# A change to a kernel

A Trainium2 kernel in raw Bass. Each change is traced through the code before it is run; then its result is given, and at the end why.

## The inputs

From the reference program:

~~~python
D_MODEL = 2048
BATCH = 1
SEQ = 512
DEPTH = 1
HG_WIDTH = 1024
HG_HEADS = 8
HG_HEAD_DIM = HG_WIDTH // HG_HEADS
HG_CHUNK = 32
RW_WIDTH = 1024
RW_HEAD_DIM = 64
RW_HEADS = RW_WIDTH // RW_HEAD_DIM
RW_DECAY_LORA = 64
RW_AAA_LORA = 64
RW_MV_LORA = 32
RW_GATE_LORA = 160
RW_SHIFT_WIDTH = 3 * RW_WIDTH + RW_DECAY_LORA + RW_AAA_LORA + RW_GATE_LORA
IN_WIDTH = 4 * HG_WIDTH + RW_SHIFT_WIDTH + 2 * D_MODEL
IN_SPLITS = (HG_WIDTH, 2 * HG_WIDTH, 3 * HG_WIDTH, 4 * HG_WIDTH,
             4 * HG_WIDTH + RW_SHIFT_WIDTH, 4 * HG_WIDTH + RW_SHIFT_WIDTH + D_MODEL)
RW_SPLITS = (RW_WIDTH, 2 * RW_WIDTH, 3 * RW_WIDTH, 3 * RW_WIDTH + RW_DECAY_LORA,
             3 * RW_WIDTH + RW_DECAY_LORA + RW_AAA_LORA)
N_GROUPS = 4
EXPERTS_PER_GROUP = 8
N_EXPERTS = N_GROUPS * EXPERTS_PER_GROUP
TOP_K_IN_GROUP = 2
D_EXPERT = 512
DISPATCH_BLOCK = 128
NORM_EPS = 1e-6
RW_GN_EPS = 64e-5
kernel_name = 'hybrid_hgrn2_rwkv7_hier_moe'
~~~

The reference program's inputs, by name, type and shape:

~~~text
x: float32 [1, 512, 2048]
norm_mix_w: float32 [1, 2048]
w_in: float32 [1, 2048, 11552]
hgrn_lb_raw: float32 [1, 1024]
hgrn_onorm_w: float32 [1, 128]
rw_mu: float32 [1, 3360]
rw_w0: float32 [1, 1024]
rw_w_up: float32 [1, 64, 1024]
rw_a0: float32 [1, 1024]
rw_a_up: float32 [1, 64, 1024]
rw_g_up: float32 [1, 160, 1024]
rw_k_k: float32 [1, 1024]
rw_k_a: float32 [1, 1024]
rw_r_k: float32 [1, 16, 64]
rw_ln_w: float32 [1, 1024]
rw_ln_b: float32 [1, 1024]
rw_v0: float32 [0, 1024]
rw_v_down: float32 [0, 1024, 32]
rw_v_up: float32 [0, 32, 1024]
w_branch_hg: float32 [1, 1024, 2048]
w_branch_rw: float32 [1, 1024, 2048]
w_out: float32 [1, 2048, 2048]
norm_ffn_w: float32 [1, 2048]
router_group_w: float32 [1, 2048, 4]
router_group_b: float32 [1, 4]
router_expert_w: float32 [1, 2048, 32]
router_expert_b: float32 [1, 32]
expert_w_gate: float32 [1, 32, 2048, 512]
expert_w_up: float32 [1, 32, 2048, 512]
expert_w_down: float32 [1, 32, 512, 2048]
final_norm_w: float32 [2048]
~~~

## The kernel

This version passes the check below. Parts that the changes do not touch are left out, as marked.

~~~python
from contextlib import ExitStack
import numpy as np
import concourse.bass as bass
from concourse import mybir
ALU = mybir.AluOpType
ACT = mybir.ActivationFunctionType
F32 = mybir.dt.float32
F32R = mybir.dt.float32r
BF16 = mybir.dt.bfloat16
I32 = mybir.dt.int32
U32 = mybir.dt.uint32
AX_X = mybir.AxisListType.X
P = 128
D = 2048
T = 512
# ... lines 16 to 18 left out
HEADS = WIDTH // P
HG_CHUNK = 32
RW_CHUNK = 64
# ... lines 22 to 37 left out
CONST = {n: i for i, n in enumerate(
# ... lines 39 to 66 left out
class Memory:
    def __init__(self, nc, ctx):
        self.nc, self.ctx, self.sems = nc, ctx, []
# ... lines 70 to 74 left out
    def sb(self, name, shape, dt=F32):
        return self.ctx.enter_context(self.nc.sbuf_tensor(name, shape, dt))
    def shared(self, *tiles):
        views = []
        for tile in tiles[:-1]:
            with ExitStack() as short:
                views.append(short.enter_context(self.nc.sbuf_tensor(*tile)))
        return views + [self.ctx.enter_context(self.nc.sbuf_tensor(*tiles[-1]))]
    def psum(self, name, shape, dt=F32):
        return self.ctx.enter_context(self.nc.psum_tensor(name, shape, dt))
    def sem(self, *names):
        s = [self.nc.alloc_semaphore(n) for n in names]
        self.sems += s
        return s[0] if len(s) == 1 else s
class Order:
    def __init__(self, eng, sem, base=0):
        self.eng, self.sem, self.base, self.n = eng, sem, base, 0
    def done(self, ins):
        self.n += 1
        ins.then_inc(self.sem, 1)
    def wait(self):
        self.eng.wait_ge(self.sem, self.base + self.n)
# ... lines 97 to 108 left out
def make_ring(mem, tag, sems, inner=(KT, P), depth=2):
    return {
        "raw": [mem.sb(f"{tag}_raw{s}", [P, *inner]) for s in range(depth)],
        "hi": [mem.sb(f"{tag}_hi{s}", [P, *inner], F32R) for s in range(depth)],
        "lo": [mem.sb(f"{tag}_lo{s}", [P, *inner], F32R) for s in range(depth)],
# ... lines 114 to 118 left out
def ring_load(sp, ring, slot, m, src):
    wait_apart(sp, ring["passed"], ring["lo_done"], m + 1)
    sp.dma_start(ring["raw"][slot][:], src).then_inc(ring["raw_in"][slot], 16)
def ring_hi(act, ring, slot, m, turn):
    act.wait_ge(ring["raw_in"][slot], 16 * turn + 16)
    act.wait_ge(ring["unit_done"], m + 1)
    act.activation(ring["hi"][slot][:], ring["raw"][slot][:], ACT.Copy).then_inc(ring["hi_done"], 1)
def ring_lo(dve, ring, slot, m):
    dve.wait_ge(ring["hi_done"], m + 1)
    dve.tensor_tensor(ring["lo"][slot][:], ring["raw"][slot][:], ring["hi"][slot][:].bitcast(F32),
                      ALU.subtract).then_inc(ring["lo_done"], 1)
# ... lines 130 to 135 left out
def phase_norm(nc, io, keep):
    with ExitStack() as ctx:
        mem = Memory(nc, ctx)
        x_sb = mem.sb("x_sb", [P, TT, D])
        sq = mem.sb("x_square", [P, D])
        rows = mem.sb("param_rows", [P, P])
        var, rstd, tmp = mem.sb("x_var", [P, TT]), mem.sb("x_rstd", [P, TT]), mem.sb("x_rstd_tmp", [P, TT])
# ... lines 143 to 155 left out
        def _(sp):
# ... lines 157 to 160 left out
            sp.dma_start(keep["const"][:, 0:1, :], io["square_constants"][:, 0:1, :]).then_inc(const_in, 16)
# ... lines 162 to 171 left out
            for first, src, n in lists:
                sp.dma_start(rows[first:first + n, :], src).then_inc(rows_in, 16)
# ... lines 174 to 178 left out
        def _(act):
# ... lines 180 to 182 left out
            for t in range(TT):
# ... lines 184 to 188 left out
                act.activation(tmp[:, t:t + 1], rstd[:, t:t + 1], ACT.Sqrt).then_inc(sq_done, 1)
            act.wait_ge(ring["raw_in"][0], 16)
            act.activation(ring["hi"][0][:], ring["raw"][0][:], ACT.Copy).then_inc(ring["hi_done"], 1)
            act.wait_ge(par_done, 1)
            for k in range(KT):
                act.wait_ge(turned, (TT - 1) * min(BANKS, KT) + k + 1 if k < BANKS else TT * k + TT)
                w = keep["par"][:, ROWS["norm_mix"][0] + k:ROWS["norm_mix"][0] + k + 1]
                act.activation(keep["xn_hi"][:, k, :], tr[k % BANKS][:], ACT.Copy, scale=w).then_inc(hi_done, 1)
            act.wait_ge(ring["raw_in"][1], 16)
            act.activation(ring["hi"][1][:], ring["raw"][1][:], ACT.Copy).then_inc(ring["hi_done"], 1)
        @block.vector
        def _(dve):
# ... lines 201 to 224 left out
            for k in range(KT):
                dve.wait_ge(hi_done, k + 1)
                w = keep["par"][:, ROWS["norm_mix"][0] + k:ROWS["norm_mix"][0] + k + 1]
                dve.scalar_tensor_tensor(keep["xn_lo"][:, k, :], tr[k % BANKS][:], w, keep["xn_hi"][:, k, :].bitcast(F32),
                                         ALU.mult, ALU.subtract).then_inc(lo_done, 1)
# ... lines 230 to 232 left out
        def _(pool):
            pool.wait_ge(ring["hi_done"], 1)
            pool.tensor_tensor(ring["lo"][0][:], ring["raw"][0][:], ring["hi"][0][:].bitcast(F32),
                               ALU.subtract).then_inc(ring["lo_done"], 1)
# ... lines 237 to 266 left out
def store_split(pool, io, y, row, split, count, stored):
    pool.tensor_copy(y[:, 1, :], y[:, 0, :].bitcast(F32)).then_inc(split, 1)
    wait_apart(pool, io["pool_waits"], split, count + 1)
    pool.tensor_tensor(y[:, 0, :], y[:, 0, :].bitcast(F32), y[:, 1, :].bitcast(F32), ALU.subtract).then_inc(split, 1)
    wait_apart(pool, io["pool_waits"], split, count + 2)
    pool.dma_start(io["y_split"][bass.ds(row, 1)].rearrange("a p c t -> p (a c) t"), y[:].bitcast(F32)).then_inc(stored, 16)
# ... lines 273 to 291 left out
def phase_hgrn(nc, io, keep, block, sems):
# ... lines 293 to 295 left out
    ACT_STEPS = 1
    w_in = k_tiles(io["w_in"][0])
    with ExitStack() as ctx:
        mem = Memory(nc, ctx)
        ring, z, z_read = keep["ring"], keep["z"], keep["z_read"]
        tr = [mem.psum(f"hg_tr{b}", [P, T]) for b in range(2)]
        sc, o_ps, u_ps, mn_ps = (mem.psum(n, [P, T]) for n in ("hg_sc", "hg_o", "hg_u", "hg_mn"))
        tmp_f, tmp_q, f_sb, k_sb, logf, cum, dm, dl, q_sb = (
# ... lines 304 to 310 stand in the diff
        v_tok, k_tok, scores = (mem.sb("hg_" + n, [P, TT, P]) for n in ("v_tok", "k_tok", "scores"))
        state = mem.sb("hg_state", [P, TT, P])
        o_sq, rs = mem.sb("hg_o_sq", [P, T]), mem.sb("hg_rs", [P, T])
# ... lines 314 to 320 left out
            "q_sigmoid", "qk_ready", "hg_turned", "v_tok_ready", "k_tok_ready")
        scores_done, scores_ready, update_done, state_ready = sems.sem(
# ... lines 323 to 329 stand in the diff
        chunks = lambda a, n: a[:].rearrange("p (c t) -> p c t", t=n)
        def columns(i, u):
# ... lines 332 to 368 left out
        def _(act):
            act.sem_inc(z_read[0], 1)
            act.wait_ge(const_ready, 2)
            def head(i, last):
# ... lines 373 to 379 left out
                for u in range(4 if last else UNITS):
# ... lines 381 to 384 left out
                    elif u == 1:
# ... lines 386 to 398 left out
                        act.activation(e_last[:], dl[:], ACT.Exp).then_inc(exps_ready, 1)
                    elif u == 2:
                        ring_used(act, ring, m + u)
                        act.activation(v_t[:], z[0][:], ACT.Copy).then_inc(z_read[0], 1)
                    elif u == 3:
                        act.wait_ge(turned, 2 * i + 1)
                        act.activation(v_tok[:], tr[0][:].rearrange("p (a b) -> p a b", b=P),
                                       ACT.Copy).then_inc(v_tok_ready, 1)
# ... lines 407 to 414 left out
                act.wait_ge(mean_done, i + 1)
                order.done(act.activation(rs[:], mn_ps[:], ACT.Ln, bias=eps[:], scale=1.0 / P))
# ... lines 417 to 419 left out
                    split(UNITS + 1)
                assert order.n == ACT_STEPS, order.n
# ... lines 422 to 427 stand in the diff
        @block.vector
# ... lines 429 to 434 stand in the diff
            STEPS = 3
            def head(i, last):
# ... lines 437 to 447 left out
                order.done(dve.tensor_tensor_scan(cum[:], reset[:], logf[:], 0.0, ALU.mult, ALU.add))
# ... lines 449 to 453 left out
                dve.tensor_tensor(chunks(dl, P), c[:, :, P - 1:P].to_broadcast([P, TT, P]), c,
                                  ALU.subtract).then_inc(decays_ready, 1)
# ... lines 456 to 461 left out
                for qk, e, n in ((qk_pair, e_pair, PAIR), (qk_half, e_half, P)):
                    for src, side in ((k_sb, slice(0, n // 2)), (q_sb, slice(n // 2, n))):
                        dve.tensor_tensor(chunks(qk, n)[:, :, side], chunks(src, n)[:, :, side], chunks(e, n)[:, :, side], ALU.mult)
                dve.tensor_tensor(k_last[:], k_sb[:], e_last[:], ALU.mult).then_inc(qk_ready, 1)
# ... lines 466 to 477 left out
                                             ALU.add).then_inc(state_ready, 1)
# ... lines 479 to 484 stand in the diff
                dve.wait_ge(y_free, i + 1)
                on = keep["par"][:, ROWS["onorm"][0]:ROWS["onorm"][0] + 1]
                dve.scalar_tensor_tensor(y[:, 0, :].bitcast(F32), o_sq[:], on, o_gate[:], ALU.mult, ALU.mult).then_inc(y_ready, 1)
# ... lines 488 to 494 left out
        def _(pe):
            pe.sem_inc(ring["unit_done"], 2)
            ident = keep["const"][:, CONST["ident"], :]
            def head(i, last):
                m = UNITS * i
                units = 4 if last else UNITS
                def dense(u, n):
                    if n == 0:
                        ring_ready(pe, ring, m + u)
                        pe.wait_ge(z_read[u % 2], UNITS // 2 * i + u // 2 + 1)
                    mm = dense_pass(pe, z[u % 2][:], ring, u % 2, keep["xn_hi"], keep["xn_lo"], n)
                    if n == PASSES * KT - 1:
                        mm.then_inc(ring["unit_done"], 1)
# ... lines 508 to 547 left out
                for t in range(1, TT):
                    pe.wait_ge(state_ready, (TT - 1) * i + t)
                    mm = pe.matmul(o_ps[:, tile(t)], state[:, t - 1, :], q_cum[:, tile(t)], start=False, stop=True,
# ... lines 551 to 558 stand in the diff
            with pe.Fori(0, HEADS - 1) as i:
                head(i, False)
            head(HEADS - 1, True)
def rwkv_early(mem, sems):
    early = {
        "zc": [mem.sb(f"rw_zc{u}", [P, T + 1]) for u in range(3)],
        "low": [mem.sb(f"rw_low{u}", [P, T]) for u in range(3)],
        "cum": mem.sb("rw_cum", [P, T]),
# ... lines 567 to 569 left out
    for n in ("w_wa", "w_g1", "w_g2"):
        early[n] = mem.sb("rw_" + n, [P, P])
    return early
def phase_rwkv(nc, io, keep, block, sems, early):
    PAIRS = HEADS
    N_CHUNKS = T // RW_CHUNK
# ... lines 576 to 580 left out
    BASE = (HEADS - 1) * (4 + HG_GATES) + 4
    TURN = BASE // 2
# ... lines 583 to 589 stand in the diff
        ring, z, z_read = keep["ring"], keep["z"], keep["z_read"]
        twin = [mem.psum(f"rw_b{b}", [P, 2, T]) for b in range(3)]
        zc, low, cum, reset, eps, const_ready, w_wa, w_g1, w_g2 = (early[n] for n in (
            "zc", "low", "cum", "reset", "eps", "const_ready", "w_wa", "w_g1", "w_g2"))
        r, k, v, g, e_a, kk, sq, lw, cum_x, dl, e_cum, e_neg, kh, ba = (
            mem.sb("rw_" + n, [P, T]) for n in (
                "r", "k", "v", "g", "e_a", "kk", "sq", "lw", "cum_x", "dl", "e_cum", "e_neg", "kh", "ba"))
        bonus = k
# ... lines 598 to 604 stand in the diff
        FOR_A, FOR_R, KB_TOK = range(3)
        a_tok = mem.sb("rw_a_tok", [P, QUADS, P])
        tm = mem.sb("rw_tm", [P, 2, QUADS, RW_CHUNK])
        carry = mem.sb("rw_carry", [P, N_CHUNKS, P])
        x_mat = mem.sb("rw_x_mat", [P, QUADS, 2, RW_CHUNK])
        x_tr = mem.sb("rw_x_tr", [P, QUADS, P])
        state = tm[:].rearrange("p i q t -> p (i q) t")
        g_last = mem.sb("rw_g_last", [P, N_CHUNKS])
        cols, one_ka, mus = mem.sb("rw_cols", [P, 7, 1]), mem.sb("rw_one_ka", [P, 1, 1]), mem.sb("rw_mus", [P, 3, 1])
# ... lines 614 to 619 stand in the diff
        of_chunk = lambda a: a[:].rearrange("p (q i) k -> p i q k", i=2)
        products_of = lambda b, j: b[:].rearrange("p i (q j t) -> p i q j t", j=2, t=RW_CHUNK)[:, :, :, j, :]
        dve_o, act_o, low_copied, low_ready = sems.sem("rw_dve_o", "rw_act_o", "low_copied", "low_ready")
        lora_in, lora_done, mixed = sems.sem("lora_in", "lora_done", "rw_mixed")
        w_a_ready, g_ready, kk_ready, kk_sq, kk_sum, kk_max, kk_rs = sems.sem(
            "w_a_ready", "g_ready", "kk_ready", "kk_sq", "kk_sum", "kk_max", "kk_rs")
        decays_ready, exps_ready, operands_ready = sems.sem("rw_decays_ready", "rw_exps_ready", "operands_ready")
        tok_done, tok_by_act, tok_by_dve, mats_done, mats_ready = sems.sem(
# ... lines 628 to 636 stand in the diff
        y_ready, y_stored, y_free, y_split = sems.sem("rw_y_ready", "rw_y_stored", "rw_y_free", "rw_y_split")
        last_hi, last_y = sems.sem("rw_last_y_hi", "rw_last_y")
        gate_stored, gate_free = sems.sem("rw_gate_stored", "rw_gate_free")
        BEFORE = BASE + FIRST + UNITS * (PAIRS - 1) + LAST_UNITS
        keep.update(ring_before=BEFORE, rw_gate_stored=gate_stored, rw_gates=16 * (HG_GATES * (PAIRS - 1) + LAST_UNITS),
                    rw_last_y=last_y, rw_y_stored=y_stored)
# ... lines 643 to 698 left out
        def _(act):
            act.sem_inc(y_rs, 1)
            act.wait_ge(const_ready, 2)
            def copy_out(m, u, slot):
                ring_used(act, ring, BASE + m)
                act.activation(zc[u][:, 1:T + 1], z[slot][:], ACT.Copy).then_inc(z_read[slot], 1)
# ... lines 705 to 724 left out
            def pair(p, q, half, last):
                order = Order(act, act_o, ACT_STEPS * p)
# ... lines 727 to 730 left out
                def read_out(u):
                    g = u - first_gate
                    if g < 0:
                        copy_out(m + u, u, (q + u) % 2)
                    else:
# ... lines 736 to 746 stand in the diff
                act.activation(g[:], twin[1][:, 0, :], ACT.Copy).then_inc(g_ready, 1)
                act.wait_ge(kk_max, p + 1)
                order.done(act.activation(sq[:], sq[:], ACT.Ln))
                order.wait()
                act.activation(sq[:], sq[:], ACT.Exp, scale=-0.5).then_inc(kk_rs, 1)
                act.wait_ge(decays_ready, p + 1)
                act.wait_ge(gate_free, p + 1)
                act.activation(e_neg[:], cum[:], ACT.Exp, scale=DECAY)
                act.activation(e_cum[:], cum[:], ACT.Exp, scale=-DECAY)
                act.activation(g_last[:], chunked(cum)[:, :, RW_CHUNK - 1], ACT.Exp, scale=-DECAY)
                act.activation(cum_x[:], cum_x[:], ACT.Exp, scale=-DECAY)
                act.activation(dl[:], dl[:], ACT.Exp, scale=-DECAY).then_inc(exps_ready, 1)
                act.wait_ge(tok_done, 3 * p + 1)
                for i, rows in enumerate(halves):
                    act.activation(vu[rows, i:N_CHUNKS:2, :], twin[2][rows, 0, :].rearrange("p (q f) -> p q f", f=P),
                                   ACT.Copy).then_inc(tok_by_act, 1)
                act.wait_ge(tok_done, 3 * p + 2)
                act.activation(a_tok[:], twin[2][:, 1, :].rearrange("p (q f) -> p q f", f=P), ACT.Copy).then_inc(tok_by_act, 1)
# ... lines 765 to 768 left out
                for lv in range(len(LEVELS)):
                    act.wait_ge(xtr_done, 5 * p + lv + 1)
                    act.activation(x_tr[:], twin[0][:, 0, :].rearrange("p (q s) -> p q s", s=P), ACT.Copy).then_inc(x_ready, 1)
                    if lv == 0 and not last:
# ... lines 773 to 793 stand in the diff
                    split(5)
                read_out(3)
# ... lines 796 to 798 left out
                for h, rows in enumerate(halves):
                    act.activation(y_sb[rows, :], twin[2][rows, h, :], ACT.Copy).then_inc(y_copied, 1)
                act.wait_ge(y_centered, p + 1)
                act.activation(sq[:], y_mid[:], ACT.Square).then_inc(y_sq, 1)
# ... lines 803 to 815 left out
        def _(dve):
            const = lambda n, half: keep["const"][:, CONST[n], RW_CHUNK * half:RW_CHUNK * half + RW_CHUNK]
# ... lines 818 to 826 left out
            def low_mix(u, slot, count):
                dve.wait_ge(z_read[slot], count)
                dve.tensor_tensor(y_sb[:], zc[u][:, 0:T], zc[u][:, 1:T + 1], ALU.subtract).then_inc(mixed, 1)
                dve.wait_ge(mixed, u + 1)
# ... lines 831 to 841 left out
            def pair(p, q, half, last):
# ... lines 843 to 847 left out
                order.done(dve.tensor_copy(mus[:], at_pair(keep["par"], 0, 3)))
                order.done(dve.tensor_copy(cols[:], at_pair(keep["par"], ROWS["w0"][0], 7)))
                order.done(dve.tensor_copy(one_ka[:], at_pair(keep["one_ka"], 0, 1)))
                order.wait()
# ... lines 852 to 867 stand in the diff
                order.done(tt(cum_x[:], cum[:], lw[:], ALU.subtract))
                cum_c = chunked(cum)
                tt(chunked(dl), cum_c[:, :, RW_CHUNK - 1:RW_CHUNK].to_broadcast([P, N_CHUNKS, RW_CHUNK]), cum_c,
                   ALU.subtract).then_inc(decays_ready, 1)
                dve.wait_ge(kk_sum, p + 1)
                dve.tensor_scalar(sq[:], twin[1][:, 1, :], 1e-12, None, ALU.max).then_inc(kk_max, 1)
# ... lines 874 to 878 left out
                order.done(dve.scalar_tensor_tensor(bonus[:], r[:], cols[:, R_K, :], kh[:], ALU.mult, ALU.mult))
                dve.wait_ge(kk_rs, p + 1)
                order.done(tt(kk[:], kk[:], sq[:], ALU.mult))
# ... lines 882 to 892 left out
                tt(kb[:, :, 1:3, :], quads(ba), quads(e_neg), ALU.mult).then_inc(operands_ready, 1)
                order.done(tt(kbd[:, :, 0:4:3, :], quads(kh), quads(dl), ALU.mult))
                order.wait()
                tt(kbd[:, :, 1:3, :], quads(ba), quads(dl), ALU.mult).then_inc(operands_ready, 1)
# ... lines 897 to 908 left out
                tt(every, every, eight(ident64, RW_CHUNK), ALU.add).then_inc(xm_ready, 1)
                for lv in range(len(LEVELS)):
                    dve.wait_ge(t_done, 5 * p + lv + 1)
                    tt(tm[:], head_major(twin[1]), pairs_of(steps[lv]), ALU.mult).then_inc(t_ready, 1)
                    dve.wait_ge(xmul_done, 5 * p + lv + 1)
# ... lines 914 to 929 stand in the diff
                    if h == 0:
                        dve.wait_ge(tail_by_act, ACT_TAIL * p + 4)
                    tt(r_at[halves[h]], r_at[halves[h]], products_of(twin[0], 0)[halves[h]], ALU.add).then_inc(tail_by_dve, 1)
                dve.wait_ge(s_done, (N_CHUNKS - 1) * p + 1)
                dve.tensor_copy(state[:, 1, :], twin[1][:, 1, 0:HALF]).then_inc(s_ready, 1)
                for c in range(1, N_CHUNKS - 1):
                    dve.wait_ge(s_done, (N_CHUNKS - 1) * p + c + 1)
                    dve.wait_ge(s_ready, (N_CHUNKS - 1) * p + c)
                    dve.scalar_tensor_tensor(state[:, c + 1, :], state[:, c, :], g_last[:, c:c + 1],
                                             twin[1][:, 1, HALF * c:HALF * c + HALF], ALU.mult, ALU.add).then_inc(s_ready, 1)
                split(5)
                dve.wait_ge(bonus_sum, p + 1)
                order.done(tt(bonus[:], twin[1][:, 0, :], v[:], ALU.mult))
                dve.wait_ge(mean_done, p + 1)
# ... lines 944 to 949 left out
                order.done(tt(y_mid[:], y_mid[:], bonus[:], ALU.add))
# ... lines 951 to 953 left out
                if last:
# ... lines 955 to 958 left out
                    dve.wait_ge(last_hi, 1)
                    tt(keep["y_lo"][:, KT - 1, :], y_f, y_hi.bitcast(F32), ALU.subtract).then_inc(last_y, 1)
                assert order.n == DVE_STEPS, order.n
            dve.wait_ge(keep["hg_gate_free"], HG_GATES * HEADS)
            dve.wait_ge(keep["hg_y_free"], HEADS + 1)
            dve.memset(carry[:], 0.0).then_inc(carry_zeroed, 1)
            dve.wait_ge(carry_zeroed, 1)
            dve.wait_ge(z_read[0], TURN + 4)
            dve.wait_ge(z_read[1], TURN + 4)
            with dve.Fori(0, PAIRS // 2 - 1) as j:
# ... lines 969 to 972 left out
        @block.tensor
# ... lines 974 to 979 stand in the diff
                pe.wait_ge(z_read[slot], TURN + count)
# ... lines 981 to 986 left out
            def pair(p, q, half, last):
# ... lines 988 to 994 left out
                def dense(count):
                    own = min(count, max(total - at_n[0], 0))
                    if last:
                        hg_after = count - own
                    for _ in range(own):
                        u, n = at_n[0] // (PASSES * KT), at_n[0] % (PASSES * KT)
                        slot = (q + u) % 2
                        if n == 0:
                            ring_ready(pe, ring, unit0 + u)
                            pe.wait_ge(z_read[slot], TURN + UNITS * half + (FIRST + UNITS * q + u) // 2 + 1)
                        mm = dense_pass(pe, z[slot][:], ring, slot, keep["xn_hi"], keep["xn_lo"], n)
                        if n == PASSES * KT - 1:
                            mm.then_inc(ring["unit_done"], 1)
                        if last and u == LAST_UNITS - 1 and n == HG_HALF - 1:
                            mm.then_inc(keep["xn_half_used"], 1)
                        at_n[0] += 1
                    if last and hg_after:
                        hg_half(hg_after)
# ... lines 1013 to 1015 left out
                pe.matmul(twin[0][:, 0, :], w_wa[0:HALF, :], low[0][0:HALF, :], start=True, stop=True).then_inc(lora_done, 1)
# ... lines 1017 to 1026 stand in the diff
                    mm = pe.transpose(twin[2][:, 0, P * q4:P * q4 + P], v[:, P * q4:P * q4 + P], ident)
                mm.then_inc(tok_done, 1)
                for q4 in range(QUADS):
                    mm = pe.transpose(twin[2][:, 1, P * q4:P * q4 + P], lw[:, P * q4:P * q4 + P], ident)
                mm.then_inc(tok_done, 1)
                chunk_rows = lambda a, c: a[:, c // 2, 2 * (c % 2):2 * (c % 2) + 2, :]
                for c in range(N_CHUNKS):
                    mm = pe.transpose(twin[0][:, c // 4, P * (c % 4):P * (c % 4) + P], chunk_rows(kbd, c), ident)
                mm.then_inc(tok_done, 1)
                dense(8)
# ... lines 1037 to 1053 left out
                for lv in range(len(LEVELS)):
                    pe.wait_ge(xm_ready, 6 * p + lv + 1)
# ... lines 1056 to 1065 left out
                    dense(at_level[lv])
                    wait_apart(pe, keep["pe_waits"], t_ready, 5 * p + lv + 1)
                    wait_apart(pe, keep["pe_waits"], x_ready, 5 * p + lv + 1)
                    for c in range(N_CHUNKS):
                        q4, m = c // 2, 1 - c % 2
                        for h, rows in enumerate(halves):
                            mm = pe.matmul(twin[2][halves[m], h, quad(c)], x_tr[rows, q4, RW_CHUNK * m:RW_CHUNK * m + RW_CHUNK],
                                           tm[rows, m, q4, :], start=True, stop=True, skip_group_check=True)
                    mm.then_inc(xmul_done, 1)
                    dense(at_level[lv] if lv < len(LEVELS) - 1 else 0)
                head = lambda h: slice(HALF * h, HALF * h + HALF)
                of_q = lambda c, h: slice(P * (c // 2) + HALF * h, P * (c // 2) + HALF * h + HALF)
                for c in range(N_CHUNKS):
                    i, rows = c % 2, halves[c % 2]
# ... lines 1080 to 1086 stand in the diff
                    for c in range(N_CHUNKS):
# ... lines 1088 to 1094 stand in the diff
                for c in range(N_CHUNKS):
                    q4, m = c // 2, 1 - c % 2
# ... lines 1097 to 1103 stand in the diff
                                       start=(c == 0), stop=(c == 0), skip_group_check=True)
                mm.then_inc(s_done, 1)
                for c in range(N_CHUNKS):
                    for h, rows in enumerate(halves):
                        pe.matmul(twin[2][rows, h, RW_CHUNK * c:RW_CHUNK * c + RW_CHUNK], vu[:, c, head(h)], gs[:, h, c, FOR_R, :],
                                  start=(c == 0), stop=(c == 0), skip_group_check=True)
                dense(2)
                wait_apart(pe, keep["pe_waits"], tail_by_act, ACT_TAIL * p + 4)
                wait_apart(pe, keep["pe_waits"], tail_by_dve, DVE_TAIL * p + 4)
                for c in range(1, N_CHUNKS - 1):
                    pe.wait_ge(s_ready, (N_CHUNKS - 1) * p + c)
                    pe.matmul(twin[1][:, 1, HALF * c:HALF * c + HALF], carry[:, c, :], state[:, c, :], start=False, stop=True,
                              skip_group_check=True).then_inc(s_done, 1)
                    dense(3)
                wait_apart(pe, keep["pe_waits"], tail_by_dve, DVE_TAIL * p + 6)
                wait_apart(pe, keep["pe_waits"], s_ready, (N_CHUNKS - 1) * (p + 1))
                for c in range(1, N_CHUNKS):
                    for h, rows in enumerate(halves):
# ... lines 1122 to 1128 stand in the diff
                dense(12)
                pe.wait_ge(y_sq, p + 1)
                pe.matmul(twin[0][:, 1, :], block64, sq[:], start=True, stop=True).then_inc(var_done, 1)
                dense(total)
# ... lines 1133 to 1139 left out
def merge_hi(act, keep, f):
# ... lines 1141 to 1144 left out
    act.activation(ring["hi"][slot][:], ring["raw"][slot][:], ACT.Copy).then_inc(ring["hi_done"], 1)
# ... lines 1146 to 1154 left out
def phase_merge(nc, io, keep, block, sems):
# ... lines 1156 to 1160 left out
    with ExitStack() as ctx:
        mem = Memory(nc, ctx)
# ... lines 1163 to 1170 left out
        parts, sum_ready, sum_hi, sum_lo = sems.sem("mg_parts", "sum_ready", "sum_hi", "sum_lo")
# ... lines 1172 to 1175 left out
        keep.update(branch_parts=parts, h_squares_done=squares, h_ready=h_ready)
# ... lines 1177 to 1180 left out
        def _(sp):
# ... lines 1182 to 1192 left out
            def load_gates(f, q):
                src = io["gate"].rearrange("(b f) p t -> f p b t", b=2)[bass.ds(f, 1)].rearrange("a p b t -> p (a b) t")
                sp.dma_start(gates[q][:], src).then_inc(gates_in[q], 16)
# ... lines 1196 to 1200 left out
            for dst, part in ((y_hi, 1), (y_lo, 0)):
                sp.dma_start(dst[:, 0:half, :].bitcast(F32), rows(0, half, part)).then_inc(y_in[0], 16)
            sp.wait_ge(ring["unit_done"], BEFORE + 2)
            sp.wait_ge(keep["rw_y_stored"], 16 * (HEADS - 1))
            for dst, part in ((y_hi, 1), (y_lo, 0)):
                sp.dma_start(dst[:, half:KT - 1, :].bitcast(F32), rows(half, KT - 1, part)).then_inc(y_in[1], 16)
# ... lines 1207 to 1235 left out
        def _(act):
            def hi(f, slot, turn):
                act.wait_ge(ring["raw_in"][slot], 16 * ((BEFORE + 1 - slot) // 2) + 32 * turn + 32)
                act.wait_ge(ring["unit_done"], BEFORE + f + 1)
                act.activation(ring["hi"][slot][:], ring["raw"][slot][:], ACT.Copy).then_inc(ring["hi_done"], 1)
            with act.Fori(0, half) as j:
                for q in range(2):
# ... lines 1243 to 1245 left out
                    act.activation(one(m_hi, f), merged[:], ACT.Copy).then_inc(sum_hi, 1)
# ... lines 1247 to 1257 left out
        def _(dve):
            dve.wait_ge(keep["rw_gate_stored"], keep["rw_gates"])
            with dve.Fori(0, half) as j:
                for q in range(2):
# ... lines 1262 to 1270 left out
                    dve.tensor_tensor(one(m_lo, f), merged[:], one(m_hi, f).bitcast(F32), ALU.subtract).then_inc(sum_lo, 1)
# ... lines 1272 to 1285 left out
        def _(pe):
# ... lines 1287 to 1303 left out
            for j in range(N_OUT):
                out = banks[j % 2]
                for kq in range(4):
                    f = KT + 4 * j + kq
                    if j == 0:
                        pe.wait_ge(sum_lo, 4 * kq + 4)
                    ring_ready(pe, ring, BEFORE + f)
                    w_h, w_l = tile4(ring["hi"][merge_slot(f)]), tile4(ring["lo"][merge_slot(f)])
# ... lines 1312 to 1334 left out
def load_down(sp, io, keep, e, n):
    src = io["expert_w_down"][0][e, P * n:P * (n + 1), :].rearrange("a p c -> (a p) c")
    sp.dma_start(keep["w_down"][n][:], src).then_inc(keep["down_in"][n], 16)
def route_loads(sp, io, keep):
# ... lines 1339 to 1344 left out
    sp.dma_start(pre["places"], io["square_constants"][:, len(CONST), :]).then_inc(router_in, 16)
# ... lines 1346 to 1379 left out
def moe_words():
    class Count:
        def __init__(self):
            self.words = 0
        def sb(self, name, shape, dt=F32):
            self.words += -(-int(np.prod(shape[1:])) // 32) * 32
            return np.empty(shape, np.uint8)
        def shared(self, *tiles):
            return [np.empty(t[1], np.uint8) for t in tiles[:-1]] + [self.sb(*tiles[-1])]
# ... lines 1389 to 1413 left out
def phase_route(nc, io, keep, block, mem, sems):
# ... lines 1415 to 1435 left out
    keep.update(rs_slot=rs_slot, rs_table=rs_table, wt_table=wt_table, tok_f=tok_f)
# ... lines 1437 to 1440 left out
        keep[key] = [[keep[key][0], mem.sb(f"ex_{key}0b", [P, 4, D_EXPERT])], [keep[key][1], second(n)]] + [[w, w] for w in keep[key][2:]]
    var, rstd, tmp = (mem.sb("h_" + n, [P, TT]) for n in ("var", "rstd", "rstd_tmp"))
# ... lines 1443 to 1478 left out
    after = lambda eng, name: eng.wait_ge(dve_o, at[name])
# ... lines 1480 to 1500 left out
        order = Order(dve, dve_o)
        tt, ts, stt = dve.tensor_tensor, dve.tensor_scalar, dve.scalar_tensor_tensor
# ... lines 1503 to 1606 left out
        order = keep["route_order"]
        tt, ts, stt = dve.tensor_tensor, dve.tensor_scalar, dve.scalar_tensor_tensor
# ... lines 1609 to 1654 left out
        order = keep["route_order"]
# ... lines 1656 to 1666 left out
    def _(act):
        def copy(k):
# ... lines 1669 to 1671 left out
            act.activation(h_t[k % 4], turn_ps[k % 4], ACT.Copy).then_inc(h_t_ready, 1)
        copy(0)
        after(act, "var")
        act.activation(tmp[:], rstd[:], ACT.Sqrt).then_inc(act_done, 1)
# ... lines 1676 to 1679 left out
        act.activation(lg_t[low, :], lgt_ps[low, :], ACT.Copy).then_inc(lgt_read, 1)
# ... lines 1681 to 1686 left out
    def _(pe):
        ident, ones = keep["const"][:, CONST["ident"], :], keep["const"][:, CONST["ones"], :]
# ... lines 1689 to 1745 left out
def phase_experts(nc, io, keep, block, mem, sems):
# ... lines 1747 to 1791 left out
    def _(dve):
# ... lines 1793 to 1817 left out
        def pair(i, first):
# ... lines 1819 to 1835 left out
            for c in range(2):
                dve.wait_ge(y_hi_done, i + c + 1)
                dve.tensor_tensor(by_c(y_lo, c), by_c(y, c), by_c(y_hi, c).bitcast(F32), ALU.subtract).then_inc(y_lo_done, 1)
# ... lines 1839 to 1844 left out
        order = Order(dve, dve_o)
# ... lines 1846 to 1937 left out
    def _(act):
        keep["route_exps"](act)
        n_blocks = blocks(act)
        def one(b, i, u, first):
# ... lines 1942 to 1944 left out
            act.activation(h_t, h_ps, ACT.Copy).then_inc(h_ready, 1)
# ... lines 1946 to 1948 left out
            for c in range(2):
# ... lines 1950 to 1954 left out
                if u == 1:
                    act.wait_ge(y_read, 4 * b + 2 * c + 6)
                    act.activation(by_c(y_hi, c), by_c(y, c), ACT.Copy).then_inc(y_hi_done, 1)
# ... lines 1958 to 1964 left out
        for c in range(2):
            for t in range(TT):
# ... lines 1967 to 1971 left out
                act.activation(two(junk), two(h[:, t, :]), ACT.Square, accum_out=parts[:, c, t:t + 1]).then_inc(squared, 1)
# ... lines 1973 to 2106 left out
        mem, tiles = Memory(nc, ctx), Memory(nc, trunk)
# ... lines 2108 to 2138 left out
def build(nc, io):
    with ExitStack() as ctx:
        mem = Memory(nc, ctx)
        keep = {
            "par": mem.sb("par", [P, P]), "one_ka": mem.sb("one_minus_k_a", [P, HEADS]),
            "lb": mem.sb("lb", [P, 4, HEADS]), "weights": mem.sb("weights", [P, 2, TT]),
            "pool_waits": mem.sem("pool_waits_passed"), "pe_waits": mem.sem("pe_waits_passed"),
        }
        io["pool_waits"] = keep["pool_waits"]
        keep["const_r"], keep["const"] = mem.shared(("const_as_r", [P, len(CONST), P], F32R), ("const", [P, len(CONST), P], F32))
        io["y_split"] = nc.dram_tensor("scratch_y_split", (2 * HEADS, P, 2, T), F32).ap()
# ... lines 2150 to 2183 left out
~~~

## The check

Each version is built for the chip and then run in the instruction-level simulator with its race detector on. The run must end, and the outputs must be finite and agree with the reference within bounds. A version can fail by a data race, a semaphore race, a deadlock, NaN or inf, wrong values, a read of memory that it has not written, or a refusal by the build. The simulator fills memory that was never written with NaN and refuses most reads of bytes that still belong to an earlier tile.

## Change 1, to the kernel above

~~~diff
--- before.py
+++ after.py
@@ -304,7 +304,9 @@
             mem.sb("hg_" + n, [P, T]) for n in ("tmp_f", "tmp_q", "f", "k", "logf", "cum", "dm", "dl", "q"))
         d_pair, d_half, e_pair, e_half, qk_pair, qk_half = (
             mem.sb("hg_" + n, [P, T]) for n in ("d_pair", "d_half", "e_pair", "e_half", "qk_pair", "qk_half"))
-        e_mid, e_neg, e_cum, e_last = (mem.sb("hg_" + n, [P, T]) for n in ("e_mid", "e_neg", "e_cum", "e_last"))
+        e_cum, e_last = (mem.sb("hg_" + n, [P, T]) for n in ("e_cum", "e_last"))
+        (sq_hi, e_neg), (sq_lo, e_mid) = (mem.shared((f"hg_sq_{n}", [P, T], F32R), ("hg_" + e, [P, T], F32))
+                                          for n, e in (("hi", "e_neg"), ("lo", "e_mid")))
         q_mid, q_cum, k_mid, k_last, v_t, o_gate = (
             mem.sb("hg_" + n, [P, T]) for n in ("q_mid", "q_cum", "k_mid", "k_last", "v_t", "o_gate"))
         g_last = mem.sb("hg_g_last", [P, TT])
@@ -323,7 +325,7 @@
             "scores_done", "scores_ready", "update_done", "state_ready")
         o_done, sq_ready, mean_done, rs_ready, y_ready, y_stored = sems.sem(
             "o_done", "hg_sq_ready", "hg_mean_done", "hg_rs_ready", "hg_y_ready", "hg_y_stored")
-        y_split = sems.sem("hg_y_split")
+        y_split, sq_split = sems.sem("hg_y_split", "hg_sq_split")
         gate_stored, gate_free, y_free = sems.sem("gate_stored", "gate_free", "hg_y_free")
         keep["hg_y_ready"], keep["hg_y_free"], keep["hg_gate_free"] = y_ready, y_free, gate_free
         keep["hg_y_stored"] = y_stored
@@ -422,6 +424,8 @@
             def square(i):
                 act.wait_ge(o_done, i + 1)
                 act.activation(o_sq[:], o_ps[:], ACT.Square).then_inc(sq_ready, 1)
+                act.wait_ge(sq_ready, i + 1)
+                act.activation(sq_hi[:], o_sq[:], ACT.Copy).then_inc(sq_split, 1)
             with act.Fori(0, HEADS - 1) as i:
                 head(i, False)
             head(HEADS - 1, True)
@@ -429,6 +433,8 @@
         def _(dve):
             dve.sem_inc(ring["lo_done"], 2)
             dve.sem_inc(z_read[1], 1)
+            sums = slice(CONST["ones"], CONST["block64"] + 1)
+            dve.tensor_copy(keep["const_r"][:, sums, :], keep["const"][:, sums, :])
             branch_params(dve, keep)
             dve.wait_ge(const_ready, 2)
             mask = keep["const"][:, CONST["causal"], :].rearrange("p (a t) -> p a t", a=1).to_broadcast([P, TT, P])
@@ -479,6 +485,8 @@
                 if not last:
                     ring_lo(dve, ring, 1, m + 5)
                     ring_lo(dve, ring, 0, m + 6)
+                dve.wait_ge(sq_split, 2 * i + 1)
+                dve.tensor_tensor(sq_lo[:], o_sq[:], sq_hi[:].bitcast(F32), ALU.subtract).then_inc(sq_split, 1)
                 dve.wait_ge(rs_ready, i + 1)
                 order.done(dve.tensor_tensor(o_sq[:], o_ps[:], rs[:], ALU.mult))
                 order.wait()
@@ -551,8 +559,10 @@
                                    skip_group_check=True)
                 mm.then_inc(o_done, 1)
                 fill(units * PASSES * KT)
-                pe.wait_ge(sq_ready, i + 1)
-                pe.matmul(mn_ps[:], keep["const"][:, CONST["ones"], :], o_sq[:], start=True, stop=True).then_inc(mean_done, 1)
+                pe.wait_ge(sq_split, 2 * i + 2)
+                ones = keep["const_r"][:, CONST["ones"], :]
+                pe.matmul(mn_ps[:], ones, sq_hi[:], start=True, stop=False)
+                pe.matmul(mn_ps[:], ones, sq_lo[:], start=False, stop=True).then_inc(mean_done, 1)
                 if not last:
                     for n in range(PASSES * KT):
                         dense(UNITS, n)
@@ -583,7 +593,7 @@
     HG_HALF = PASSES * KT // 2
     DECAY = float(np.exp(-0.5))
     DVE_STEPS = 26
-    ACT_STEPS = 2
+    ACT_STEPS = 3
     w_in = k_tiles(io["w_in"][0])
     with ExitStack() as ctx:
         mem = Memory(nc, ctx)
@@ -598,7 +608,8 @@
         y_out = mem.sb("rw_y_out", [P, 2, T], F32R)
         gates, g_rs = (e_neg, e_cum, cum_x, dl), ba
         QUADS = N_CHUNKS // 2
-        kb, kbd = (mem.sb("rw_" + n, [P, QUADS, 4, RW_CHUNK]) for n in ("kb", "kbd"))
+        (kb_r, kb), (kbd_r, kbd) = (mem.shared((f"rw_{n}_r", [P, 2, T], F32R), ("rw_" + n, [P, QUADS, 4, RW_CHUNK], F32))
+                                    for n in ("kb", "kbd"))
         ar = mem.sb("rw_ar", [P, N_CHUNKS, 2, RW_CHUNK])
         vu = mem.sb("rw_vu", [P, N_CHUNKS, P])
         gs = mem.sb("rw_gs", [P, 2, N_CHUNKS, 3, RW_CHUNK])
@@ -614,6 +625,7 @@
         y_sb, y_mid, at_turned = cum, lw, lw[:].rearrange("p (q i t) -> p q i t", i=2, t=RW_CHUNK)
         halves = (slice(0, HALF), slice(HALF, P))
         W0, A0, K_K, K_A, R_K, LN_W, LN_B = range(7)
+        kk_parts, bonus_parts = ([a[:, n, :] for n in range(2)] for a in (kbd_r, kb_r))
         quads = lambda a: a[:].rearrange("p (q i t) -> p q i t", i=2, t=RW_CHUNK)
         head_major = lambda b: b[:, :, 0:QUADS * RW_CHUNK].rearrange("p h (q t) -> p h q t", t=RW_CHUNK)
         chunked = lambda a: a[:].rearrange("p (c t) -> p c t", t=RW_CHUNK)
@@ -628,9 +640,11 @@
             "tok_done", "tok_by_act", "tok_by_dve", "mats_done", "mats_ready")
         xm_ready, xtr_done, x_ready, t_done, t_ready, xmul_done = sems.sem(
             "xm_ready", "xtr_done", "x_ready", "t_done", "t_ready", "xmul_done")
-        akv_done, e_done, carry_done, tail_by_act, tail_by_dve, s_done, s_ready = sems.sem(
-            "akv_done", "e_done", "carry_done", "tail_by_act", "tail_by_dve", "s_done", "rw_s_ready")
+        tail_done, tail_by_act, tail_by_dve, s_done, s_ready = sems.sem(
+            "tail_done", "tail_by_act", "tail_by_dve", "s_done", "rw_s_ready")
         ACT_TAIL, DVE_TAIL = 4, 6
+        PE_TAIL, AKV, E_OF, CARRY = 4, 1, 2, 4
+        sum_lo, bonus_hi = sems.sem("rw_sum_lo", "rw_bonus_hi")
         carry_zeroed = sems.sem("carry_zeroed")
         y_done, y_copied, mean_done, y_centered, y_sq, var_done, y_rs, bonus_sum = sems.sem(
             "rw_y_done", "y_copied", "rw_mean_done", "y_centered", "y_sq", "rw_var_done", "y_rs", "bonus_sum")
@@ -736,11 +750,13 @@
                         ring_used(act, ring, BASE + m + u)
                         act.activation(gates[g][:], z[(q + u) % 2][:], ACT.Sigmoid).then_inc(z_read[(q + u) % 2], 1)
                 split(1)
+                act.wait_ge(kk_ready, p + 1)
+                order.done(act.activation(sq[:], kk[:], ACT.Square))
+                order.wait()
+                act.activation(kk_parts[0], sq[:], ACT.Copy).then_inc(kk_sq, 1)
                 act.wait_ge(lora_done, 3 * p + 4)
                 act.wait_ge(mixed, p + 4)
                 act.activation(lw[:], twin[0][:, 0, :], ACT.Sigmoid, bias=cols[:, W0, :]).then_inc(w_a_ready, 1)
-                act.wait_ge(kk_ready, p + 1)
-                act.activation(sq[:], kk[:], ACT.Square).then_inc(kk_sq, 1)
                 act.wait_ge(lora_done, 3 * p + 5)
                 act.activation(e_a[:], twin[0][:, 1, :], ACT.Sigmoid, bias=cols[:, A0, :]).then_inc(w_a_ready, 1)
                 act.wait_ge(lora_done, 3 * p + 6)
@@ -773,21 +789,24 @@
                         read_out(1)
                     if lv == (0 if last else 1):
                         split(3)
+                    if lv == 2:
+                        act.wait_ge(operands_ready, 2 * p + 2)
+                        act.activation(bonus_parts[0], bonus[:], ACT.Copy).then_inc(bonus_hi, 1)
                     if lv == 4:
                         read_out(2)
                         if last:
                             merge_hi(act, keep, 0)
                         else:
                             split(4)
-                act.wait_ge(akv_done, p + 1)
+                act.wait_ge(tail_done, PE_TAIL * p + AKV)
                 act.activation(vu[halves[1], 0:N_CHUNKS:2, :], twin[0][halves[1], 0, :].rearrange("p (q f) -> p q f", f=P),
                                ACT.Copy).then_inc(tail_by_act, 1)
                 for h in range(2):
-                    act.wait_ge(e_done, 2 * p + h + 1)
+                    act.wait_ge(tail_done, PE_TAIL * p + E_OF + h)
                     act.activation(gs[halves[0], h, 1:N_CHUNKS:2, FOR_R:, :],
                                    twin[1][halves[0], h, :].rearrange("p (q j t) -> p q j t", j=2, t=RW_CHUNK),
                                    ACT.Copy).then_inc(tail_by_act, 1)
-                act.wait_ge(carry_done, p + 1)
+                act.wait_ge(tail_done, PE_TAIL * p + CARRY)
                 act.activation(of_chunk(carry)[halves[0], :, :, 0:HALF], products_of(twin[0], 1)[halves[0]], ACT.Copy
                                ).then_inc(tail_by_act, 1)
                 if not last:
@@ -852,16 +871,20 @@
                 for u in (1, 2):
                     n = FIRST + UNITS * (q - 1) + u
                     dve.wait_ge(z_read[n % 2], TURN + UNITS * half + n // 2 + 2)
-                for src, dst, tmp, n in ((zc[0], r, cum, 0), (zc[1], k, lw, 1), (zc[2], v, dl, 2)):
-                    order.done(tt(tmp[:], src[:, 0:T], src[:, 1:T + 1], ALU.subtract))
-                order.wait()
-                for src, dst, tmp, n in ((zc[0], r, cum, 0), (zc[1], k, lw, 1), (zc[2], v, dl, 2)):
-                    ins = dve.scalar_tensor_tensor(dst[:], tmp[:], mus[:, n, :], src[:, 1:T + 1], ALU.mult, ALU.add)
-                    if n < 2:
-                        order.done(ins)
-                ins.then_inc(mixed, 1)
+                shift = lambda u, tmp: tt(tmp[:], zc[u][:, 0:T], zc[u][:, 1:T + 1], ALU.subtract)
+                mix = lambda u, tmp, dst: dve.scalar_tensor_tensor(dst[:], tmp[:], mus[:, u, :], zc[u][:, 1:T + 1], ALU.mult, ALU.add)
+                order.done(shift(1, lw))
+                order.done(shift(0, cum))
+                order.wait()
+                order.done(mix(1, lw, k))
+                order.done(shift(2, dl))
                 order.wait()
                 dve.tensor_scalar(kk[:], k[:], cols[:, K_K, :], None, ALU.mult).then_inc(kk_ready, 1)
+                order.done(mix(0, cum, r))
+                mix(2, dl, v).then_inc(mixed, 1)
+                order.wait()
+                dve.wait_ge(kk_sq, p + 1)
+                tt(kk_parts[1], sq[:], kk_parts[0].bitcast(F32), ALU.subtract).then_inc(sum_lo, 1)
                 dve.wait_ge(w_a_ready, 2 * p + 1)
                 order.done(dve.tensor_tensor_scan(cum[:], reset[:], lw[:], 0.0, ALU.mult, ALU.add))
                 order.wait()
@@ -914,16 +937,19 @@
                     tt(x_mat[:], x_mat[:], head_major(twin[2]).rearrange("p h q t -> p q h t"), ALU.add).then_inc(xm_ready, 1)
                     if lv == (0 if last else 1):
                         split(3)
-                dve.wait_ge(akv_done, p + 1)
+                    if lv == 2:
+                        dve.wait_ge(bonus_hi, p + 1)
+                        tt(bonus_parts[1], bonus[:], bonus_parts[0].bitcast(F32), ALU.subtract).then_inc(sum_lo, 1)
+                dve.wait_ge(tail_done, PE_TAIL * p + AKV)
                 dve.tensor_copy(vu[halves[0], 1:N_CHUNKS:2, :], twin[0][halves[0], 1, :].rearrange("p (q f) -> p q f", f=P)
                                 ).then_inc(tail_by_dve, 1)
                 split(4)
                 for h in range(2):
-                    dve.wait_ge(e_done, 2 * p + h + 1)
+                    dve.wait_ge(tail_done, PE_TAIL * p + E_OF + h)
                     dve.tensor_copy(gs[halves[1], h, 0:N_CHUNKS:2, FOR_R:, :],
                                     twin[2][halves[1], h, :].rearrange("p (q j t) -> p q j t", j=2, t=RW_CHUNK)
                                     ).then_inc(tail_by_dve, 1)
-                dve.wait_ge(carry_done, p + 1)
+                dve.wait_ge(tail_done, PE_TAIL * p + CARRY)
                 dve.tensor_copy(of_chunk(carry)[halves[1], :, :, HALF:P], products_of(twin[0], 1)[halves[1]]).then_inc(tail_by_dve, 1)
                 r_at = ar[:].rearrange("p (q i) j t -> p i q j t", i=2)[:, :, :, 1, :]
                 for h in (1, 0):
@@ -974,6 +1000,7 @@
         def _(pe):
             ident = keep["const"][:, CONST["ident"], :]
             block64 = keep["const"][:, CONST["block64"], :]
+            block64_r = keep["const_r"][:, CONST["block64"], :]
             pe.sem_inc(lora_done, 3)
             def whole_unit(m, slot, count):
                 ring_ready(pe, ring, BASE + m)
@@ -1017,10 +1044,11 @@
                 pe.matmul(twin[0][:, 1, :], w_wa[HALF:P, :], low[0][HALF:P, :], start=True, stop=True).then_inc(lora_done, 1)
                 pe.matmul(twin[1][:, 0, :], w_g1[:], low[1][:], start=True, stop=False)
                 pe.matmul(twin[1][:, 0, :], w_g2[:], low[2][:], start=False, stop=True).then_inc(lora_done, 1)
-                dense(42)
-                pe.wait_ge(kk_sq, p + 1)
-                pe.matmul(twin[1][:, 1, :], block64, sq[:], start=True, stop=True).then_inc(kk_sum, 1)
-                dense(45)
+                dense(38)
+                pe.wait_ge(sum_lo, 2 * p + 1)
+                pe.matmul(twin[1][:, 1, :], block64_r, kk_parts[0], start=True, stop=False)
+                pe.matmul(twin[1][:, 1, :], block64_r, kk_parts[1], start=False, stop=True).then_inc(kk_sum, 1)
+                dense(53)
                 pe.wait_ge(operands_ready, 2 * p + 2)
                 pe.wait_ge(w_a_ready, 2 * p + 2)
                 for q4 in range(QUADS):
@@ -1080,7 +1108,7 @@
                     for h in range(2):
                         mm = pe.matmul(twin[0][halves[1 - i], i, of_q(c, h)], gs[rows, h, c, FOR_A, :], vu[rows, c, head(h)],
                                        start=True, stop=True, skip_group_check=True)
-                mm.then_inc(akv_done, 1)
+                mm.then_inc(tail_done, 1)
                 dense(4)
                 wait_apart(pe, keep["pe_waits"], xm_ready, 6 * p + 6)
                 for h in range(2):
@@ -1088,7 +1116,7 @@
                         q4, m = c // 2, 1 - c % 2
                         mm = pe.matmul(twin[1 + m][halves[m], h, P * q4:P * q4 + P], x_mat[halves[m], q4, h, :],
                                        gs[halves[m], h, c, FOR_R:, :], start=True, stop=True, skip_group_check=True)
-                    mm.then_inc(e_done, 1)
+                    mm.then_inc(tail_done, 1)
                 dense(6)
                 wait_apart(pe, keep["pe_waits"], tail_by_act, ACT_TAIL * p + 3)
                 wait_apart(pe, keep["pe_waits"], tail_by_dve, DVE_TAIL * p + 3)
@@ -1097,7 +1125,7 @@
                     for h, rows in enumerate(halves):
                         mm = pe.matmul(twin[0][rows, c % 2, P * q4:P * q4 + P], a_tok[halves[m], q4, head(h)],
                                        gs[halves[m], h, c, FOR_R:, :], start=True, stop=True, skip_group_check=True)
-                mm.then_inc(carry_done, 1)
+                mm.then_inc(tail_done, 1)
                 for c in range(N_CHUNKS - 1):
                     for h, rows in enumerate(halves):
                         mm = pe.matmul(twin[1][rows, 1, HALF * c:HALF * c + HALF], gs[:, h, c, KB_TOK, :], vu[:, c, head(h)],
@@ -1122,7 +1150,9 @@
                         mm = pe.matmul(twin[2][rows, h, RW_CHUNK * c:RW_CHUNK * c + RW_CHUNK], state[rows, c, :], ar[rows, c, 1, :],
                                        start=False, stop=True, skip_group_check=True)
                 mm.then_inc(y_done, 1)
-                pe.matmul(twin[1][:, 0, :], block64, bonus[:], start=True, stop=True).then_inc(bonus_sum, 1)
+                pe.wait_ge(sum_lo, 2 * p + 2)
+                pe.matmul(twin[1][:, 0, :], block64_r, bonus_parts[0], start=True, stop=False)
+                pe.matmul(twin[1][:, 0, :], block64_r, bonus_parts[1], start=False, stop=True).then_inc(bonus_sum, 1)
                 dense(12)
                 pe.wait_ge(y_copied, 2 * p + 2)
                 pe.matmul(twin[0][:, 0, :], block64, y_sb[:], start=True, stop=True).then_inc(mean_done, 1)
~~~

### Trace

1. Hunks in order.
- hgrn tiles: `e_neg` and `e_mid` become shared with the F32R views `sq_hi` and `sq_lo`.
- hgrn semaphores: `sq_split` is new.
- ACT `square`: a copy into `sq_hi`.
- DVE start: an in-place copy of the constants `ones`..`block64` into `const_r`.
- DVE head: `sq_lo = o_sq - sq_hi`.
- PE mean: two F32R matmuls into `mn_ps`.
- rwkv: `ACT_STEPS` goes to 3. `kb` and `kbd` gain F32R views, giving `kk_parts` (over `kbd`) and `bonus_parts` (over `kb`).
- Semaphores: `akv_done`, `e_done` and `carry_done` become `tail_done`; `sum_lo` and `bonus_hi` are new.
- ACT: the kk square moves ahead of the sigmoids; `bonus_parts[0]` is made at lv 2.
- DVE: shifts and mixes are reordered; both low parts are added.
- PE: split matmuls for `kk_sum` and `bonus_sum`; `dense(42)/dense(45)` become `dense(38)/dense(53)`.

2. Do the views overlay the right bytes? `shared` allocates the first tile, frees it, and allocates the second. `[P, T]` is 2048 bytes per partition in both dtypes. `kb_r` `[P, 2, T]` is 1024 words; `kb` with QUADS = 4 is 4*4*64 = 1024 words. Sizes match and SBUF use does not grow. Each helper returns two entries, so the unpacking fits.

3. `sq_split` counts. Head 0: ACT brings it to 1, DVE waits `2 * i + 1` = 1 and brings it to 2, PE waits 2. Head 3: ACT 7, DVE waits 7 and gives 8, PE waits 8. Head 7: 15, then 16. Can ACT's next increment stand in for DVE's? ACT's square(i+1) waits `o_done` i+2, and PE issues that head's output only after mean i, which already waited for 2i+2. The counts cannot be swapped.

4. Overwrites in hgrn. `e_neg` and `e_mid` serve the q/k products that precede the scores and output, so `o_done` i+1 follows them. In the next head ACT refills both tiles after its own `act.wait_ge(mean_done, i + 1)`, when the mean matmuls have finished reading. DVE overwrites `o_sq` only after `rs_ready`, which follows the mean; its own read came before.

5. Can DVE's new wait deadlock the mean? DVE reaches it after `ring_lo(..., m + 5)` and `ring_lo(..., m + 6)`. With 32 gate units, 7*2 + 7*2 + 4 = 32 gives HG_GATES = 2 and UNITS = 6. `ring_hi` for m+6 waits `unit_done` m+7; with the initial 2 this means units through m+4, and PE's `fill(units * PASSES * KT)` before the mean covers through m+5. Is ACT's split of m+6 before `mean_done`? That line is left out, but the only printed split after the Ln is `split(UNITS + 1)`, and the three hidden lines between leave room for little more than the wait, the exp and the `if`. No cycle follows from the printed lines. The last head skips those two ring steps.

6. The constants. DVE rounds them in place, each element onto itself, so a two-port mode harms nothing. The first PE reader of `ones` follows `sq_split` 2, signalled by a later DVE instruction on DVE's strict FIFO queue; `block64_r` follows `sum_lo`. The completion of the DMA that filled them is in a left-out part, as is the position of the two entries in CONST. Values such as 1 are exact in the rounded format. Both operands of each new matmul are F32R, written as F32R by ACT or DVE, N = 512, one bank each.

7. Accumulation: `mn_ps`, `twin[1][:, 1, :]` and `twin[1][:, 0, :]` each get start=True then start=False back to back. The Trainium skill's PSUM page says the first clears the written-bits of the bank and the second adds. Nothing opens another group in that bank between them.

8. kk path, pair 0. DVE: shift(1), shift(0), wait, mix(1) and shift(2), wait, `kk` gives `kk_ready` 1, then mix(0), and mix(2) gives `mixed`. mix(0) reads `cum`, covered by the first wait; mix(2) reads `dl`, covered by the second. Recorded steps are 3 shifts plus mixes 1 and 0 = 5, as before, so `DVE_STEPS` 26 holds. ACT adds one `order.done` for the square, matching 3. The copy follows `order.wait()`. ACT's sigmoid into `lw` still waits `mixed` p+4, after the mixes that read `lw`.

9. Does the earlier square hit an old reader of `sq`? The last is PE's variance matmul of pair p-1; its `var_done` feeds the normalisation that DVE consumes before starting pair p and giving `kk_ready`. DVE then waits `kk_sq` p+1. Formerly its next wait was `w_a_ready`, also behind ACT's `split(1)`, so the new wait is met no later on ACT's queue.

10. `kk_parts` over `kbd`: old `kbd` readers are the transposes of `tok_done` 3p, long finished. The new `kbd` is written after `dve.wait_ge(kk_sum, p + 1)`, when both matmuls have read. `sum_lo` has one producer: 1, 2 in pair 0; 7, 8 in pair 3; 15, 16 in pair 7. PE waits for 2p+1 and 2p+2.

11. `bonus_parts` over `kb`: ACT writes at lv 2, after `xtr_done` 5p+3, and PE matmuls complete in order, so the matrices that read `kb` are done. `operands_ready` 2p+2 follows DVE's write of `bonus`. DVE's low half follows `bonus_hi`. DVE rewrites `bonus` after `bonus_sum`, and the next `kb` too. The tail reads `KB_TOK` in `gs`, not `kb`.

12. `tail_done` per pair: 4p+1 for akv, 4p+2 and 4p+3 for the e pair, 4p+4 for carry. Waits use AKV 1, E_OF 2 + h, CARRY 4. One engine increments in order, four times.

13. Dense counts. Is a ring wait now met too early? One unit is 48 products. Before the kk wait there are 4 fewer, which is safer. Through `dense(8)` the printed sum goes from 95 to 99, so with no earlier dense, unit 2 would now start there. It needs `read_out(0)` and split 2. These must sit in left-out lines; ACT's printed copies before them need only `tok_done` 3p+2, which PE has already issued. If those left-out lines first waited for the matrices, PE would hang. Any dense count in the hidden lines before the lora matmuls is unknown too, so this stays open as a risk. `split(1)` concerns unit m+1 and needs only unit m-1, finished by `dense(total)` of the previous pair.

14. Weighing: no printed line yields a race, a wrong value or an illegal operand. The riskiest new access is ACT's write of `bonus_parts[0]` over `kb`, closed by `act.wait_ge(xtr_done, 5 * p + lv + 1)`. The remaining doubt is the 95-to-99 shift, then the unseen arrival of the constants. The forecast is a pass.

Verdict before the run: it passes the check (chance of passing: 78 in 100).

### Result

The version read memory that it had not written, or went out of bounds.

~~~text
RuntimeError: Attempt to read data for sbuf tensor const (id: 11) accessed memory that's potentially conflicting with
  - const_as_r (line 81, 
~~~

## Trying a fix

The message, cut after "line 81", refuses a read through `const` (id 11) of bytes that the overlapping view `const_as_r` holds. Change 1 set it off with `dve.tensor_copy(keep["const_r"][:, sums, :], ...)`: it rewrites `ones` through `block64` under the earlier tile's name. Later printed readers still use the other name: `block64` in the rwkv PE part, for the mean and variance matmuls, and `ones` in the route PE part. In-place equality of values does not move ownership back. A repair must make these readers name `const_r`, viewed as F32, as other F32R tiles already are. A separate rounded tile would need space whose total is not printed. Any entries between the two names would also be taken, so the copy should name just the two.

~~~diff
--- before.py
+++ after.py
@@ -434,6 +434,6 @@
             dve.sem_inc(ring["lo_done"], 2)
             dve.sem_inc(z_read[1], 1)
-            sums = slice(CONST["ones"], CONST["block64"] + 1)
-            dve.tensor_copy(keep["const_r"][:, sums, :], keep["const"][:, sums, :])
+            for n in ("ones", "block64"):
+                dve.tensor_copy(keep["const_r"][:, CONST[n], :], keep["const"][:, CONST[n], :])
             branch_params(dve, keep)
             dve.wait_ge(const_ready, 2)
@@ -1000,5 +1000,5 @@
         def _(pe):
             ident = keep["const"][:, CONST["ident"], :]
-            block64 = keep["const"][:, CONST["block64"], :]
+            block64 = keep["const_r"][:, CONST["block64"], :].bitcast(F32)
             block64_r = keep["const_r"][:, CONST["block64"], :]
             pe.sem_inc(lora_done, 3)
@@ -1716,5 +1716,5 @@
     @block.tensor
     def _(pe):
-        ident, ones = keep["const"][:, CONST["ident"], :], keep["const"][:, CONST["ones"], :]
+        ident, ones = keep["const"][:, CONST["ident"], :], keep["const_r"][:, CONST["ones"], :].bitcast(F32)
         h_ready = keep["h_ready"]
         def turn(i):
~~~

Every printed reader of the two rounded entries now names the view that wrote them, and no other entry is taken. No space or semaphore count changes, and values such as 1 survive the rounding. The risk is a left-out line that reads `ones` or `block64` through `const`, or copies all constants in a later phase; the dense-count doubt and the arrival of the constants also remain. A pass is more likely than not. Chance of passing: 66 in 100.

The patched version passed the check.

The run confirms the ownership conflict; the patched version was not run on a chip. The message is cut before it names an instruction, so which read was refused first is not shown. The patch mends names: the matmuls read the same bytes as before, now through `const_r`. Apart from the copy, now two instructions that skip any entries between the two names, the program is the same, so the patch only quiets the check. It gives up no overlap and no part of the change. No run tested the three hunks alone, and the two-name loop guards against entries in the left-out list, likely unneeded if the two are neighbours. The try says that a repair must rename the readers, which is too strong: separate F32R tiles for the rounded entries would also remove the conflict, if there is space for them.

## Why change 1 failed

The rule is the check's own, stated with it and borne out by the runs: most reads are refused where the bytes belong to another tile, whatever their value. Entry 0 arrives through `const` by the printed DMA; the loads of the other entries are left out. Before the change no printed line wrote through `const_r`, so these reads met bytes under their own name.

On a chip (not run), a name owns nothing. If the constants are exact in the rounded format, which is likely but not printed, the copy rewrites equal bytes and only the checker objects.

The trace in hindsight. Step 6 left the gap. What it says of the in-place copy, a two-port mode and DVE's order before the first `block64_r` read answers other questions. It tested only readers through the new name. Two printed lines side by side would have shown the fault: `block64 = keep["const"][:, CONST["block64"], :]` stays next to `block64_r = keep["const_r"][...]`, and the `y_sb` mean matmul still uses `block64` after the copy.

Step 2 compared sizes for the new shared pairs and never asked, for the old pair `const_as_r`/`const`, which name wrote last before each read. Step 14 weighed a race, a wrong value and an illegal operand, and left out the refused read that the check also makes a failure, so its forecast of a pass was false. It ranked `bonus_parts[0]` over `kb` as riskiest; the patched version keeps that overlay and passes. The doubt of step 13 about 95 against 99 is no fault either: the patched version keeps `dense(38)` and `dense(53)`.

To carry over. When a change writes through one of two tensors that share bytes, list every later read through the other name, over the whole written slice. Under this simulator most of these reads need either a fresh write under their own name or to be made through the name that wrote last, even where the values would be identical; a separate tile for the written entries would also remove the conflict.
